# A change to a kernel

A Trainium2 kernel in raw Bass. Each change is traced through the code before it is run; then its result is given, and at the end why.

## The inputs

From the reference program:

~~~python
D_MODEL = 1024
BATCH = 1
SEQ = 256
DEPTH = 1
N_META = 16
BLOCK = 128
PREFIX = BLOCK
N_PAD = PREFIX - N_META
ATT_HEADS = 16
ATT_KV_HEADS = 2
ATT_GROUP = ATT_HEADS // ATT_KV_HEADS
ATT_HEAD_DIM = 64
WINDOW = 128
RET_HEADS = 4
RET_KEY_DIM = 128
RET_VALUE_DIM = 256
ATT_Q_W = ATT_HEADS * ATT_HEAD_DIM
ATT_KV_W = ATT_KV_HEADS * ATT_HEAD_DIM
RET_QK_W = RET_HEADS * RET_KEY_DIM
RET_V_W = RET_HEADS * RET_VALUE_DIM
GATE_W = 2 * D_MODEL
SPLIT_POINTS = (ATT_Q_W,
                ATT_Q_W + ATT_KV_W,
                ATT_Q_W + 2 * ATT_KV_W,
                ATT_Q_W + 2 * ATT_KV_W + RET_QK_W,
                ATT_Q_W + 2 * ATT_KV_W + 2 * RET_QK_W,
                ATT_Q_W + 2 * ATT_KV_W + 2 * RET_QK_W + RET_V_W,
                ATT_Q_W + 2 * ATT_KV_W + 2 * RET_QK_W + 2 * RET_V_W)
IN_WIDTH = ATT_Q_W + 2 * ATT_KV_W + 2 * RET_QK_W + 2 * RET_V_W + GATE_W
N_EXPERTS = 32
TOP_K = 4
D_FF = 1024
SWIGLU_ALPHA = 1.702
SWIGLU_LIMIT = 7.0
EPS = 1e-5
def setup_inputs(seed: int = 0) -> dict:
    key = jax.random.key(seed)
    ks = jax.random.split(key, 20)
    f32 = jnp.float32
    nrm = lambda k, s, sc: jax.random.normal(k, s, f32) * sc
    return {
        "x": nrm(ks[0], (BATCH, SEQ, D_MODEL), 1.0),
        "meta_tokens": nrm(ks[1], (N_META, D_MODEL), 1.0),
        "mix_norm_gain": 1.0 + nrm(ks[2], (DEPTH, D_MODEL), 0.02),
        "w_in": nrm(ks[3], (DEPTH, D_MODEL, IN_WIDTH), D_MODEL ** -0.5),
        "q_norm_gain": 1.0 + nrm(ks[4], (DEPTH, ATT_HEAD_DIM), 0.02),
        "k_norm_gain": 1.0 + nrm(ks[5], (DEPTH, ATT_HEAD_DIM), 0.02),
        "attn_sinks": nrm(ks[6], (DEPTH, ATT_HEADS), 0.5),
        "w_attn_branch": nrm(ks[7], (DEPTH, ATT_Q_W, D_MODEL), ATT_Q_W ** -0.5),
        "w_ret_branch": nrm(ks[8], (DEPTH, RET_V_W, D_MODEL), RET_V_W ** -0.5),
        "w_out": nrm(ks[9], (DEPTH, D_MODEL, D_MODEL), D_MODEL ** -0.5),
        "ffn_norm_gain": 1.0 + nrm(ks[10], (DEPTH, D_MODEL), 0.02),
        "w_router": nrm(ks[11], (DEPTH, D_MODEL, N_EXPERTS), D_MODEL ** -0.5),
        "b_router": nrm(ks[12], (DEPTH, N_EXPERTS), 0.01),
        "w_gate_up": nrm(ks[13], (DEPTH, N_EXPERTS, D_MODEL, 2 * D_FF), D_MODEL ** -0.5),
        "b_gate_up": nrm(ks[14], (DEPTH, N_EXPERTS, 2 * D_FF), 0.01),
        "w_down": nrm(ks[15], (DEPTH, N_EXPERTS, D_FF, D_MODEL), D_FF ** -0.5),
        "b_down": nrm(ks[16], (DEPTH, N_EXPERTS, D_MODEL), 0.01),
    }
def setup_inputs(seed=0):
    import zlib
    import numpy as np
    out = dict(_drawn_inputs(seed))
    spreads = {}
    factors = {'q_norm_gain': 6.981,
     'k_norm_gain': 4.021,
     'b_router': 3.115,
     'b_gate_up': 8.0,
     'b_down': 8.0}
    for name, (base, spread) in spreads.items():
        noise = np.random.default_rng([zlib.crc32(name.encode()), seed]).standard_normal(out[name].shape)
        drawn = base * np.exp(spread * noise) if base else spread * noise
        out[name] = __import__('jax').numpy.asarray(drawn.astype(out[name].dtype))
    for name, factor in factors.items():
        out[name] = (out[name] * factor).astype(out[name].dtype)
    return out
~~~

## The kernel

This version passes the check below. Parts that the changes do not touch are left out, as marked.

~~~python
from contextlib import ExitStack
import numpy as np
import concourse.bass as bass
from concourse import mybir
F32 = mybir.dt.float32
I32 = mybir.dt.int32
U32 = mybir.dt.uint32
ALU = mybir.AluOpType
ACT = mybir.ActivationFunctionType
AX = mybir.AxisListType
P = 128
D = 1024
KC = D // P
META, TOK = 16, 256
ALL = META + TOK
BLK = 128
HEADS, DH = 16, 64
PAIRS = HEADS // 2
RH, RDK, RDV = 4, 128, 256
EXPERTS, TOPK, FF = 32, 4, 1024
EPS = 1e-5
ALPHA, LIMIT = 1.702, 7.0
SLOTS = 12
SPARES, REUSED = 6, 4
UCOL = 256
CAP = 64
B1K, B2K = META + BLK, META + 2 * BLK
SCW = B1K + B2K
MASKED = -1.0e30
UNITS = (["kv"] + ["q"] * 4 + ["rq"] * 2 + ["rk"] * 2 + ["rg"] * 4 + ["ga"] * 2 + ["rv"] * 4
         + ["wa"] * 2 + ["ga", "wa"] * 2 + ["gr", "wr"] * 4 + ["out"] * 4)
NU = len(UNITS)
def chunk_table():
    seen, table = {}, []
    for u in UNITS:
        for half in range(2):
            kind = ("k", "v")[half] if u == "kv" else u
            n = seen.get(kind, 0)
            table.append((kind, n))
            seen[kind] = n + 1
    return table
CHUNKS = chunk_table()
AT = {c: i for i, c in enumerate(CHUNKS)}
CONST_COLS = {}
def _const_layout():
    at = 0
    for name, n in (("ones", P), ("ident", P), ("heads2", P), ("halves", 2), ("eps", 1), ("eps64", 1), ("slopes", 2 * HEADS),
                    ("tri", P), ("iota", TOK), ("alibi", SCW), ("decay", RH * TOK), ("decay_meta", RH * TOK)):
        CONST_COLS[name] = (at, n)
        at += n
    return at
N_CONST = _const_layout()
N_CONST_EARLY = CONST_COLS["tri"][0]
PARAM_COLS = {}
def _param_layout():
    at = 0
    for name, n in (("mix_gain", KC), ("ffn_gain", KC), ("q_gain", 1), ("k_gain", 1), ("sinks", HEADS),
                    ("b_router", EXPERTS), ("w_router", KC * EXPERTS), ("b_gate_up", EXPERTS * 16)):
        PARAM_COLS[name] = (at, n)
        at += n
    return at
N_PARAM = _param_layout()
def constants():
    t = np.zeros((P, N_CONST), np.float64)
    def put(name, a):
        at, n = CONST_COLS[name]
        t[:a.shape[0], at:at + n] = a.reshape(a.shape[0], n)
    p = np.arange(P)
    put("ones", np.ones((P, P)))
    put("ident", np.eye(P))
    put("heads2", (p[:, None] // DH == p[None, :] // DH) * 1.0)
    put("halves", (p[:, None] // DH == np.arange(2)[None]) * 1.0)
    put("eps", np.full((P, 1), EPS))
    put("eps64", np.full((P, 1), DH * EPS))
    slope = 2.0 ** (-8.0 * np.arange(1, HEADS + 1) / HEADS)
    by_pair = np.stack([slope[:PAIRS], slope[PAIRS:]], 1)
    put("slopes", np.broadcast_to(by_pair[None, None], (P, 2, PAIRS, 2)))
    put("tri", (p[:, None] < p[None, :]) * 1.0)
    put("iota", np.broadcast_to(np.arange(TOK)[None], (P, TOK)))
    near = np.where(p[:, None] >= p[None, :], -(p[:, None] - p[None, :]), MASKED)
    far = np.where(p[None, :] > p[:, None], -(BLK + p[:, None] - p[None, :]), MASKED)
    m = np.arange(META)[None]
    put("alibi", np.concatenate([-(META + p[:, None] - m), near, -(META + BLK + p[:, None] - m), far, near], 1))
    gamma = 1.0 - 2.0 ** (-5.0 - np.arange(RH))
    q = np.arange(TOK)
    scale = RDK ** -0.5
    d1 = q[None, :] - p[:, None]
    put("decay", np.where(d1[:, None] >= 0, gamma[None, :, None] ** np.maximum(d1, 0)[:, None], 0.0) * scale)
    dm = META + q[None, :] - np.arange(META)[:, None]
    put("decay_meta", gamma[None, :, None] ** dm[:, None] * scale)
    return t.astype(np.float32)
def build(nc, xT, mix_w, consts, params, b_down, w_gate_up, w_down, out):
    with ExitStack() as ctx:
        def sem(name):
            return ctx.enter_context(nc.semaphore(name))
        ring = ctx.enter_context(nc.sbuf_tensor("ring", [P, SLOTS, 2048], F32))
        arena_bytes = 113280
        arena = ctx.enter_context(nc.sbuf_tensor("arena", [P, arena_bytes // 4], F32))
        cursor = [0]
        def region(cols):
            at = cursor[0]
            cursor[0] += cols
            assert cursor[0] * 4 <= arena_bytes, (cursor[0] * 4, arena_bytes)
            return arena[:, at:at + cols]
        def cut(reg, at, shape, parts=P):
            n = int(np.prod(shape))
            v = reg[0:parts, at:at + n]
            if len(shape) == 2:
                return v.rearrange("p (a b) -> p a b", b=shape[1])
            if len(shape) == 3:
                return v.rearrange("p (a b c) -> p a b c", b=shape[1], c=shape[2])
            return v
        x_sb = cut(region(KC * ALL), 0, (KC, ALL))
        r_u = region(KC * ALL)
        u_sb, u2T = cut(r_u, 0, (KC, ALL)), cut(r_u, 0, (KC, TOK))
        r_q = region(KC * TOK)
        qT, sig_rg, merged = (cut(r_q, 0, (KC, TOK)) for _ in range(3))
# ... lines 118 to 128 left out
        xeT = cut(r_rq, 0, (KC, 2 * CAP))
        rt = 1024
        logits, chosen, wgt, posm = (cut(r_rq, rt + 64 * i, (2, EXPERTS)) for i in range(4))
        top8 = cut(r_rq, rt + 256, (2, 8))
        top8i = cut(r_rq, rt + 272, (2, 8)).bitcast(U32)
        top8f = cut(r_rq, rt + 288, (2, 8))
        neg_top, wsum, wrec = (cut(r_rq, rt + 304 + 2 * i, (2,)) for i in range(3))
        n_max, n_over, n_tmp = (cut(r_rq, rt + 310 + i, (1,)) for i in range(3))
        last_pair_i = cut(r_rq, rt + 314, (1,)).bitcast(I32)
        count = cut(r_rq, rt + 316, (EXPERTS,))
        root_tok, r_tok = (cut(r_rq, rt + 348 + 2 * i, (2,)) for i in range(2))
        wgtT = cut(r_rq, rt + 352, (TOK,), EXPERTS)
        r_rv = region(3 * D)
        kz = cut(r_rv, 0, (2, ALL))
        v_kv = cut(r_rv, 2 * ALL, (2, P))
        v_meta = cut(r_rv, 2 * ALL + 2 * P, (P,), META)
        rv_tok, rv_meta = cut(r_rv, 0, (2, D)), cut(r_rv, 2 * D, (D,), META)
        hsq = cut(r_rv, 0, (KC, TOK))
        gu_raw = cut(r_rv, 0, (16, P))
        r_p = region(2 * 2 * SCW + 4 * BLK + 6 * BLK)
        prob = cut(r_p, 0, (2, 2, SCW))
        probT_meta = cut(r_p, 4 * SCW, (4, BLK), META)
        probT = cut(r_p, 4 * SCW + 4 * BLK, (6, BLK))
        sel, selw, selwT = cut(r_p, 0, (2, 2 * CAP)), cut(r_p, 256, (2, 2 * CAP)), cut(r_p, 512, (TOK,))
        rs, rs_meta = cut(r_p, 0, (RH, 3 * BLK)), cut(r_p, RH * 3 * BLK, (RH, TOK), META)
        r_tmp = region(4 * 2 * TOK)
        tmp, sq = (cut(r_tmp, 1024 * i, (2, 2 * TOK)) for i in range(2))
        r_mix = region(ALL)
        root = region(ALL)
        par = region(N_PARAM)
        b_dn = cut(region(D), 0, (D,), EXPERTS)
        con = region(N_CONST)
        small = region(96)
        q_norm, q_rho, q_slope = (cut(small, 32 * i, (2, PAIRS, 2)) for i in range(3))
        v_tok = region(2)
        hit = r_gate[:, 0:2 * TOPK * EXPERTS].rearrange("p (t r e) -> p t r e", t=2, r=TOPK)
        soft = region(40)
        s_max, s_neg, s_sink, s_esink, s_sum, s_den, s_rec = (cut(soft, 4 * i, (2, 2)) for i in range(7))
        def const(name, parts=P):
            at, n = CONST_COLS[name]
            return con[0:parts, at:at + n]
        at = CONST_COLS["decay"][0]
        spare = (r_att[:, 0:2048], r_rg, r_tmp, con[:, at:at + 2048], r_p[:, 768:768 + 2048], r_u[:, 0:2048])
        assert len(spare) == SPARES
        def param(name):
            at, n = PARAM_COLS[name]
            return par[:, at:at + n]
        ones, ident = const("ones"), const("ident")
        decay = const("decay").rearrange("p (h q) -> p h q", h=RH)
        decay_meta = const("decay_meta", META).rearrange("p (h q) -> p h q", h=RH)
        sinks = param("sinks").rearrange("p (j x) -> p j x", x=2)
        w_rt = param("w_router").rearrange("p (k e) -> p k e", k=KC)
        b_gu = param("b_gate_up").rearrange("p (e c) -> p e c", e=EXPERTS)
        slopes = const("slopes").rearrange("p (b j x) -> p b j x", b=2, x=2)
        ps = ctx.enter_context(nc.psum_tensor("ps", [P, 8, 512], F32))
        PROJ, SCORE, PT_META, PT, PV = 0, 2, 4, 5, 7
        COUNT, WT, LOGIT = 2, 3, 3
        GATE, UP, Y = 0, 2, 4
        y_ps = ps[:, Y:Y + 4, :].rearrange("p b (c t) -> p (b c) t", t=TOK)
        landed = [sem(f"landed{i}") for i in range(SLOTS)]
        spare_landed = [sem(f"spare_landed{i}") for i in range(SPARES)]
        x_in = [sem("x_in0"), sem("x_in1")]
        early_in, params_in, late_in, bdown_in = sem("early_in"), sem("params_in"), sem("late_in"), sem("bdown_in")
        gained = sem("gained")
        squared = sem("squared")
        mix_stat = sem("mix_stat")
        mix_root = sem("mix_root")
        mix_r = sem("mix_r")
        zeros_set = sem("zeros_set")
        proj_done, proj_read = sem("proj_done"), sem("proj_read")
        k_sq, k_stat, k_root = sem("k_sq"), sem("k_stat"), sem("k_root")
        k_ready, v_turned, v_ready = sem("k_ready"), sem("v_turned"), sem("v_ready")
        q_sq, q_stat, q_root, q_ready = sem("q_sq"), sem("q_stat"), sem("q_root"), sem("q_ready")
        scored, score_read, biased = sem("scored"), sem("score_read"), sem("biased")
        exped, prob_ready = sem("exped"), sem("prob_ready")
        turned, turn_read, att_done, att_read = sem("turned"), sem("turn_read"), sem("att_done"), sem("att_read")
        sig_done = sem("sig_done")
        rv_turned, rv_read = sem("rv_turned"), sem("rv_read")
        rscored, rscore_read = sem("rscored"), sem("rscore_read")
        ret_done, ret_sq, ret_stat, ret_root, ret_ready = (sem("ret_done"), sem("ret_sq"), sem("ret_stat"),
                                                          sem("ret_root"), sem("ret_ready"))
        gate_sig = sem("gate_sig")
        h_sq, h_root, h_r, u2_ready = sem("h_sq"), sem("h_root"), sem("h_r"), sem("u2_ready")
        u2_turned, u2tok_ready = sem("u2_turned"), sem("u2tok_ready")
        logit_done, top_ready, route_exp = sem("logit_done"), sem("top_ready"), sem("route_exp")
        chosen_ready, counted, pairs_ready = sem("chosen_ready"), sem("counted"), sem("pairs_ready")
        wgt_ready, wgt_turned, wgtT_ready = sem("wgt_ready"), sem("wgt_turned"), sem("wgtT_ready")
        sel_ready, selw_ready = sem("sel_ready"), sem("selw_ready")
        units_used, first_half = sem("units_used"), sem("first_half")
        gathered, xe_ready = sem("gathered"), sem("xe_ready")
        raw_copied, gu_turned, gate_read = sem("raw_copied"), sem("gu_turned"), sem("gate_read")
        up_biased, gate_ready = sem("up_biased"), sem("gate_ready")
        sig_ready, act_ready, eout_ready = sem("sig_ready"), sem("act_ready"), sem("eout_ready")
        selw_turned, selwT_ready = sem("selw_turned"), sem("selwT_ready")
        summed, final_ready, stored = sem("summed"), sem("final_ready"), sem("stored")
        vec_step = sem("vec_step")
        def unit_place(n, q):
            pair_no = n if isinstance(n, int) else None
            if pair_no == 0 and SLOTS <= q < SLOTS + SPARES:
                return spare[q - SLOTS], spare_landed[q - SLOTS], 16
            if pair_no == 1 and 6 <= q < 6 + REUSED:
                i = SPARES - REUSED + q - 6
                return spare[i], spare_landed[i], 32
            if pair_no == 0 and q < SLOTS:
                skipped = 0
            elif pair_no == 0 or (pair_no == 1 and q < 6):
                skipped = SPARES
            else:
                skipped = SPARES + REUSED
            turn_no = NU + q - skipped
            return ring[:, turn_no % SLOTS], landed[turn_no % SLOTS], 32 * n + 16 * (turn_no // SLOTS + 1)
        block = ctx.enter_context(nc.Block())
        @block.sync
        def _(sp):
# ... lines 243 to 248 left out
            def pair_units(n, lap):
                pair_no = n if isinstance(n, int) else None
                for q in range(24):
                    j, x = divmod(q, 2)
                    if pair_no is None:
                        place, arrived, _ = unit_place(2, q)
                    else:
                        place, arrived, _ = unit_place(n, q)
                    if pair_no == 0 and q < SLOTS:
                        sp.wait_ge(proj_done, 2 * (NU + q - SLOTS + 1))
                    elif pair_no == 0 and q < SLOTS + SPARES:
                        if q == SLOTS + SPARES - 1:
                            sp.wait_ge(u2_turned, 2)
                    elif pair_no == 0 or (pair_no == 1 and q < 6):
                        sp.wait_ge(units_used, 24 * n + q - SLOTS - SPARES + 1)
                    elif pair_no == 1 and q < 6 + REUSED + SLOTS:
                        sp.wait_ge(units_used, 24 * n + q - SLOTS - REUSED + 1)
                    else:
# ... lines 267 to 290 left out
        def _(pool):
            for n, v in enumerate((kz[DH:P, 0, :], kz[0:DH, 1, :])):
                if n >= 1:
                    pool.wait_ge(zeros_set, n)
                nc.gpsimd.memset(v, 0.0).then_inc(zeros_set, 1)
        @block.tensor
        def _(pe):
            mm, turn = nc.tensor.matmul, nc.tensor.transpose
            def project(c):
                kind, i = CHUNKS[c]
                unit, half = divmod(c, 2)
                if half == 0:
                    pe.wait_ge(landed[unit % SLOTS], 16 * (unit // SLOTS + 1))
                if c >= 2:
                    pe.wait_ge(proj_read, c - 1)
                if kind == "wa" and i == 0:
                    pe.wait_ge(att_read, PAIRS)
                if kind == "wr" and i == 0:
                    pe.wait_ge(ret_ready, RH)
                if kind == "out" and i == 0:
                    pe.wait_ge(proj_read, c)
                w = ring[:, unit % SLOTS].rearrange("p (k n) -> p k n", k=KC)
                for k in range(KC):
                    if kind == "wa":
                        rhs = attT[:, k]
                    elif kind == "wr":
                        rhs = rgT[:, k]
                    elif kind == "out":
                        rhs = merged[:, k]
                    elif kind in ("k", "v", "rk", "rv"):
                        rhs = u_sb[:, k]
                    else:
                        rhs = u_sb[:, k, META:ALL]
                    last = mm(ps[:, PROJ + half, 0:rhs.shape[-1]], w[:, k, half * P:(half + 1) * P], rhs,
                              start=(k == 0), stop=(k == KC - 1))
                last.then_inc(proj_done, 1)
            def mix_stats():
                for k in range(KC):
                    if k % 4 == 0:
                        pe.wait_ge(squared, k // 4 + 1)
                    last = mm(ps[:, SCORE, 0:ALL], ones, xsq[:, k], start=(k == 0), stop=(k == KC - 1))
                last.then_inc(mix_stat, 1)
            def mix_stats_by_token():
                for b in range(2):
                    for k in range(KC):
                        last = mm(ps[:, PV, 32 + b:33 + b], xsq[:, k, META + b * BLK:META + (b + 1) * BLK],
                                  ones[:, 0:1], start=(k == 0), stop=(k == KC - 1))
                last.then_inc(mix_stat, 1)
            def q_stats(j):
                pe.wait_ge(q_sq, j + 1)
                if j == 0:
                    pe.wait_ge(mix_root, 2)
                for b in range(2):
                    at = b * HEADS + 2 * j
                    last = mm(ps[:, PV, at:at + 2], sq[:, j % 2, b * BLK:(b + 1) * BLK], const("halves"),
                              start=True, stop=True)
                last.then_inc(q_stat, 1)
            def scores(j):
                if j == 0:
                    pe.wait_ge(q_ready, 1)
                    pe.wait_ge(k_ready, 2)
                    pe.wait_ge(zeros_set, 2)
                else:
                    pe.wait_ge(score_read, j)
                for x in range(2):
                    mm(ps[:, SCORE + x, 0:B1K], qT[:, j, 0:BLK], kz[:, x, 0:B1K], start=True, stop=True)
                    last = mm(ps[:, SCORE + x, B1K:SCW], qT[:, j, BLK:TOK], kz[:, x, :], start=True, stop=True)
                last.then_inc(scored, 1)
            def turn_probs(j):
                pe.wait_ge(prob_ready, j + 1)
                if j >= 1:
                    pe.wait_ge(turn_read, j)
                for x in range(2):
                    p_x = prob[:, j % 2, x]
                    for b, at in ((0, 0), (1, B1K)):
                        turn(ps[0:META, PT_META, (2 * b + x) * BLK:(2 * b + x + 1) * BLK], p_x[:, at:at + META], ident)
                    for c, at in enumerate((META, B1K + META, B1K + META + BLK)):
                        last = turn(ps[:, PT + x, c * BLK:(c + 1) * BLK], p_x[:, at:at + BLK], ident)
                last.then_inc(turned, 1)
# ... lines 370 to 386 left out
            def turn_value(i):
                bank = PT_META + i % 2
                pe.wait_ge(proj_read, AT[("rv", i)] + 1)
                if i >= 2:
                    pe.wait_ge(rv_read, i - 1)
                t = tmp[:, i % 2]
                turn(ps[0:META, bank, 0:P], t[:, 0:META], ident)
                turn(ps[:, bank, P:2 * P], t[:, META:META + BLK], ident)
                turn(ps[:, bank, 2 * P:3 * P], t[:, META + BLK:ALL], ident).then_inc(rv_turned, 1)
            def ret_scores(h):
                if h == 0:
                    pe.wait_ge(score_read, PAIRS)
                else:
                    pe.wait_ge(rscore_read, h)
                q = rqT[:, h]
                mm(ps[:, SCORE, 0:TOK], rkT[:, h, META:META + BLK], q, start=True, stop=True)
                mm(ps[:, SCORE, TOK:TOK + BLK], rkT[:, h, META + BLK:ALL], q[:, BLK:TOK], start=True, stop=True)
                mm(ps[0:META, SCORE + 1, 0:TOK], rkT[:, h, 0:META], q, start=True, stop=True).then_inc(rscored, 1)
            def ret_bank(h):
                return (SCORE, SCORE + 1, PT + 1, PV)[h]
            def retain(h):
                pe.wait_ge(rscore_read, RH)
                pe.wait_ge(rv_read, 2 * RH)
                bank = ret_bank(h)
                for v in range(2):
                    f = slice((2 * h + v) * P, (2 * h + v + 1) * P)
                    o = ps[:, bank, v * TOK:(v + 1) * TOK]
                    mm(o, rv_meta[:, f], rs_meta[:, h], start=True, stop=False, skip_group_check=True)
                    mm(o, rv_tok[:, 0, f], rs[:, h, 0:TOK], start=False, stop=False, skip_group_check=True)
                    last = mm(o[:, BLK:TOK], rv_tok[:, 1, f], rs[:, h, TOK:TOK + BLK], start=False, stop=True,
                              skip_group_check=True)
                last.then_inc(ret_done, 1)
            def ret_stats(h):
                pe.wait_ge(ret_sq, h + 1)
                bank = PT_META + h % 2
                if h >= 2:
                    pe.wait_ge(ret_root, h - 1)
                for v in range(2):
                    last = mm(ps[:, bank, 0:TOK], ones, sq[:, h % 2, v * TOK:(v + 1) * TOK], start=(v == 0), stop=(v == 1))
                last.then_inc(ret_stat, 1)
            pe.wait_ge(early_in, 16)
# ... lines 428 to 433 left out
            pe.wait_ge(k_sq, 1)
            mm(ps[:, PT + 1, 0:ALL], const("heads2"), sq[:, 0, 0:ALL], start=True, stop=True).then_inc(k_stat, 1)
            pe.wait_ge(proj_read, AT[("v", 0)] + 1)
            turn(ps[0:META, PT_META, 0:P], tmp[:, 1, 0:META], ident)
            turn(ps[:, PT, 0:P], tmp[:, 1, META:META + BLK], ident)
            turn(ps[:, PT, P:2 * P], tmp[:, 1, META + BLK:ALL], ident).then_inc(v_turned, 1)
            for j in range(PAIRS):
                project(AT[("q", j)] + 1)
# ... lines 442 to 460 left out
                turn_value(2 * h)
            project(AT[("wa", 0)])
            turn_value(2 * RH - 1)
            project(AT[("wa", 1)])
            retain(0)
            retain(1)
            project(AT[("wa", 2)])
            ret_stats(0)
            retain(2)
            project(AT[("wa", 3)])
            ret_stats(1)
            retain(3)
            project(AT[("ga", 4)])
            ret_stats(2)
            project(AT[("ga", 5)])
            ret_stats(3)
            for c in range(AT[("ga", 5)] + 1, AT[("out", 0)]):
                project(c)
            def route(k):
                pe.wait_ge(u2_ready, k + 1)
                pe.wait_ge(h_sq, k + 1)
                for t in range(2):
                    block_t = slice(t * P, (t + 1) * P)
                    mm(ps[:, LOGIT, t * EXPERTS:(t + 1) * EXPERTS], u2T[:, k, block_t], w_rt[:, k],
                       start=(k == 0 and t == 0), stop=(k == KC - 1), skip_group_check=True)
                    at = 2 * EXPERTS + t
                    last = mm(ps[:, LOGIT, at:at + 1], hsq[:, k, block_t], ones[:, 0:1],
                              start=False, stop=(k == KC - 1), skip_group_check=True)
                last.then_inc(logit_done, 1)
            for k in range(KC):
                project(AT[("out", k)])
                if k >= 1:
                    route(k - 1)
            route(KC - 1)
            for t in range(2):
                for k in range(KC):
                    last = turn(ps[:, Y + 2 * t + k // 4, (k % 4) * P:(k % 4 + 1) * P], u2T[:, k, t * P:(t + 1) * P], ident)
                last.then_inc(u2_turned, 1)
            pe.wait_ge(chosen_ready, 1)
            mm(ps[:, COUNT, 0:EXPERTS], const("tri"), chosen[:, 0], start=True, stop=True)
            mm(ps[:, COUNT, EXPERTS:2 * EXPERTS], ones, chosen[:, 0], start=True, stop=False)
            mm(ps[:, COUNT, EXPERTS:2 * EXPERTS], const("tri"), chosen[:, 1], start=False, stop=True)
            mm(ps[:, COUNT, 2 * EXPERTS:3 * EXPERTS], ones, chosen[:, 0], start=True, stop=False)
            mm(ps[:, COUNT, 2 * EXPERTS:3 * EXPERTS], ones, chosen[:, 1], start=False, stop=True).then_inc(counted, 1)
            def gather():
                for k in range(KC):
                    o = ps[:, GATE + k // 4, (k % 4) * P:(k % 4 + 1) * P]
                    for t in range(2):
                        last = mm(o, u2tok[:, t, k * P:(k + 1) * P], sel[:, t], start=(t == 0), stop=(t == 1))
                last.then_inc(gathered, 1)
            def unit_landed(n, q):
                place, arrived, value = unit_place(n, q)
                pe.wait_ge(arrived, value)
                return place
            def gate_up(n):
                pe.wait_ge(xe_ready, n + 1)
                if not (isinstance(n, int) and n == 0):
                    pe.wait_ge(eout_ready, 2 * n)
                    pe.wait_ge(selwT_ready, n)
                for q in range(16):
                    j, x = divmod(q, 2)
                    w, half = unit_landed(n, q), slice(x * CAP, (x + 1) * CAP)
                    for b in range(4):
                        last = mm(ps[half, GATE + b], xeT[:, j, half], w[:, b * 512:(b + 1) * 512],
                                  start=(j == 0), stop=(j == 7))
                    last.then_inc(units_used, 1)
            def turn_hidden(n):
                pe.wait_ge(raw_copied, 2 * n + 2)
                for c in range(16):
                    last = turn(ps[:, GATE + c // 4, (c % 4) * P:(c % 4 + 1) * P], gu_raw[:, c], ident)
                last.then_inc(gu_turned, 1)
            def turn_weighted(n, last_pair):
                pe.wait_ge(selw_ready, n + 1)
                if last_pair:
                    pe.wait_ge(gate_read, n + 1)
                else:
                    pe.wait_ge(xe_ready, n + 2)
                for t in range(2):
                    last = turn(ps[:, GATE, t * P:(t + 1) * P], selw[:, t], ident)
                last.then_inc(selw_turned, 1)
            def down(n, last_pair):
                pe.wait_ge(act_ready, n + 1)
                for q in range(16, 24):
                    if q == 22:
                        turn_weighted(n, last_pair)
                    j, x = divmod(q, 2)
                    w, half = unit_landed(n, q), slice(x * CAP, (x + 1) * CAP)
                    for b in range(2):
                        for f in range(2):
                            k = 2 * (j - 8) + f
                            last = mm(ps[half, UP + b], e_act[:, k, half],
                                      w[:, f * D + b * 512:f * D + (b + 1) * 512], start=(k == 0), stop=(k == 7))
                        if q == 23 and b == 0:
                            last.then_inc(first_half, 1)
                    last.then_inc(units_used, 1)
            def add_back(c0, c1):
                for c in range(c0, c1):
                    last = mm(y_ps[:, c], e_out[:, c * P:(c + 1) * P], selwT, start=False, stop=False,
                              skip_group_check=True)
                return last
            def start_output(c0, c1):
                pe.wait_ge(bdown_in, 16)
                for c in range(c0, c1):
                    mm(y_ps[:, c], b_dn[:, c * P:(c + 1) * P], wgtT, start=(c % 2 == 0), stop=False,
                       skip_group_check=True)
            def pair(n, first, last_pair):
# ... lines 567 to 600 left out
        def _(act):
            A = nc.scalar.activation
# ... lines 603 to 610 left out
            act.wait_ge(mix_stat, 1)
            A(root, ps[:, SCORE, 0:ALL], ACT.Sqrt, bias=const("eps"), scale=1.0 / D).then_inc(mix_root, 1)
            act.wait_ge(params_in, 16)
            act.wait_ge(proj_read, 1)
            A(sq[:, 0, 0:ALL], tmp[:, 0, 0:ALL], ACT.Square).then_inc(k_sq, 1)
            def query(j):
                c = AT[("q", j)]
                act.wait_ge(proj_done, c + 1)
                if j >= 2:
                    act.wait_ge(q_stat, j - 1)
                if j == 0:
                    act.wait_ge(k_stat, 1)
                A(sq[:, j % 2, 0:TOK], ps[:, PROJ + c % 2, 0:TOK], ACT.Square).then_inc(q_sq, 1)
                act.wait_ge(proj_read, c)
                A(qT[:, j], ps[:, PROJ + c % 2, 0:TOK], ACT.Copy, scale=param("q_gain")).then_inc(proj_read, 1)
            act.wait_ge(mix_stat, 2)
            A(v_tok, ps[:, PV, 32:34], ACT.Copy, scale=1.0 / D).then_inc(mix_root, 1)
            query(0)
            act.wait_ge(mix_r, 1)
            A(root, ps[:, PT + 1, 0:ALL], ACT.Sqrt, bias=const("eps"), scale=1.0 / DH).then_inc(k_root, 1)
            act.wait_ge(v_turned, 1)
            A(v_meta, ps[0:META, PT_META, 0:P], ACT.Copy)
            A(v_kv, ps[:, PT, 0:2 * P].rearrange("p (c f) -> p c f", c=2), ACT.Copy).then_inc(v_ready, 1)
            for j in range(1, PAIRS):
                query(j)
            act.wait_ge(q_stat, PAIRS)
            act.wait_ge(mix_r, 2)
            for b in range(2):
                A(q_norm[:, b], ps[:, PV, b * HEADS:(b + 1) * HEADS].rearrange("p (j x) -> p j x", x=2), ACT.Sqrt,
                  bias=v_tok[:, b:b + 1]).then_inc(q_root, 1)
            for i in range(PAIRS + 1):
                if i > 0:
                    j = i - 1
                    act.wait_ge(turned, j + 1)
                    if j >= 1:
                        act.wait_ge(att_done, j)
                    A(probT_meta, ps[0:META, PT_META].rearrange("p (a b) -> p a b", b=BLK), ACT.Copy)
                    A(probT.rearrange("p (x c) q -> p x (c q)", x=2), ps[:, PT:PT + 2, 0:3 * BLK],
                      ACT.Copy).then_inc(turn_read, 1)
                if i < PAIRS:
                    act.wait_ge(biased, i + 1)
                    for x in range(2):
                        for b, (lo, hi) in enumerate(((0, B1K), (B1K, SCW))):
                            v = prob[:, i % 2, x, lo:hi]
                            A(v, v, ACT.Exp, bias=s_neg[:, b, x:x + 1], scale=q_rho[:, b, i, x:x + 1],
                              accum_out=s_sum[:, b, x:x + 1])
                    A(s_esink, s_sink, ACT.Exp).then_inc(exped, 1)
                if i > 0:
                    act.wait_ge(att_done, i)
                    A(attT[:, i - 1], ps[:, PV, 0:TOK], ACT.Copy).then_inc(att_read, 1)
            act.wait_ge(proj_read, AT[("ga", 3)] + 1)
            for h in range(RH):
                A(sig_rg[:, 2 * h:2 * h + 2], rgT[:, 2 * h:2 * h + 2], ACT.Sigmoid).then_inc(sig_done, 1)
            A(gate_sb, gate_sb, ACT.Sigmoid).then_inc(gate_sig, 4)
            def value_read(i):
                act.wait_ge(rv_turned, i + 1)
                bank = PT_META + i % 2
                f = slice(i * P, (i + 1) * P)
                A(rv_meta[:, f], ps[0:META, bank, 0:P], ACT.Copy)
                A(rv_tok[:, :, f], ps[:, bank, P:3 * P].rearrange("p (c f) -> p c f", c=2), ACT.Copy).then_inc(rv_read, 1)
            for i in range(2 * RH):
                value_read(i)
            def ret_bank(h):
                return (SCORE, SCORE + 1, PT + 1, PV)[h]
            def ret_square(h):
                act.wait_ge(ret_done, h + 1)
                if h >= 2:
                    act.wait_ge(ret_stat, h - 1)
                A(sq[:, h % 2], ps[:, ret_bank(h)], ACT.Square).then_inc(ret_sq, 1)
            def ret_sqrt(h):
                act.wait_ge(ret_stat, h + 1)
                if h >= 1:
                    act.wait_ge(ret_ready, h)
                A(root[:, 0:TOK], ps[:, PT_META + h % 2, 0:TOK], ACT.Sqrt, bias=const("eps"),
                  scale=1.0 / RDV).then_inc(ret_root, 1)
            ret_square(0)
            ret_square(1)
            ret_sqrt(0)
            ret_square(2)
            ret_sqrt(1)
            ret_square(3)
            ret_sqrt(2)
            ret_sqrt(3)
            for kind in ("ga", "gr"):
                for i in range(4 if kind == "ga" else 0, KC):
                    act.wait_ge(proj_read, AT[(kind, i)] + 1)
                    A(gate_sb[:, i % 4], gate_sb[:, i % 4], ACT.Sigmoid).then_inc(gate_sig, 1)
            for k in range(KC):
                act.wait_ge(proj_read, AT[("out", k)] + 1)
                A(hsq[:, k], x_sb[:, k, META:ALL], ACT.Square).then_inc(h_sq, 1)
            act.wait_ge(logit_done, KC)
            A(root_tok, ps[:, LOGIT, 2 * EXPERTS:2 * EXPERTS + 2], ACT.Sqrt, bias=const("eps"),
              scale=1.0 / D).then_inc(h_root, 1)
            act.wait_ge(top_ready, 1)
            for t in range(2):
                A(wgt[:, t], logits[:, t], ACT.Exp, bias=neg_top[:, t:t + 1]).then_inc(route_exp, 1)
            act.wait_ge(h_r, 1)
            for t in range(2):
                act.wait_ge(u2_turned, t + 1)
                A(u2tok[:, t].rearrange("p (b f) -> p b f", b=2), ps[:, Y + 2 * t:Y + 2 * t + 2], ACT.Copy,
                  scale=r_tok[:, t:t + 1]).then_inc(u2tok_ready, 1)
            act.wait_ge(wgt_turned, 1)
            A(wgtT, ps[0:EXPERTS, WT, 0:TOK], ACT.Copy).then_inc(wgtT_ready, 1)
            def pair(n):
                act.wait_ge(units_used, 24 * n + 16)
                A(gu_raw[:, 0:8].rearrange("p (b c) f -> p b (c f)", b=2), ps[:, GATE:GATE + 2],
                  ACT.Copy).then_inc(raw_copied, 1)
                act.wait_ge(gate_ready, n + 1)
                A(e_sig, e_gate, ACT.Sigmoid, scale=ALPHA).then_inc(sig_ready, 1)
                act.wait_ge(selw_turned, n + 1)
                A(selwT, ps[:, GATE, 0:TOK], ACT.Copy).then_inc(selwT_ready, 1)
                act.wait_ge(first_half, n + 1)
                A(e_out[:, 0:512], ps[:, UP], ACT.Copy).then_inc(eout_ready, 1)
                act.wait_ge(units_used, 24 * n + 24)
                A(e_out[:, 512:D], ps[:, UP + 1], ACT.Copy).then_inc(eout_ready, 1)
            act.wait_ge(pairs_ready, 1)
            final = act.value_load(last_pair_i[0:1, :], min_val=15, max_val=63)
# ... lines 728 to 730 left out
        def _(dve):
            V = nc.vector
            steps = [0]
            def link(ins):
                steps[0] += 1
                ins.then_inc(vec_step, 1)
                dve.wait_ge(vec_step, steps[0])
            dve.wait_ge(params_in, 16)
            for h in range(2):
                dve.wait_ge(x_in[h], 16)
                for k in range(4 * h, 4 * h + 4):
                    last = V.tensor_scalar(u_sb[:, k], x_sb[:, k], param("mix_gain")[:, k:k + 1], None, ALU.mult)
                last.then_inc(gained, 1)
            dve.wait_ge(mix_root, 1)
            V.reciprocal(r_mix, root).then_inc(mix_r, 1)
            dve.wait_ge(mix_r, 1)
            def evict(c, dst):
                n = dst.shape[-1]
                dve.wait_ge(proj_done, c + 1)
                V.tensor_tensor(dst, ps[:, PROJ + c % 2, 0:n], r_mix[:, ALL - n:ALL], ALU.mult).then_inc(proj_read, 1)
            evict(0, tmp[:, 0, 0:ALL])
            evict(1, tmp[:, 1, 0:ALL])
# ... lines 753 to 756 left out
            for x in range(2):
                f = slice(x * DH, (x + 1) * DH)
                V.scalar_tensor_tensor(kz[f, x], tmp[f, 0, 0:ALL], param("k_gain")[f], root[f], ALU.mult,
                                       ALU.mult).then_inc(k_ready, 1)
# ... lines 761 to 764 left out
            dve.wait_ge(late_in, 16)
            link(V.tensor_tensor(q_slope, q_norm, slopes, ALU.mult))
            def place_of(c):
                kind, i = CHUNKS[c]
                return {"rq": rqT, "rk": rkT, "rg": rgT, "ga": gate_sb}[kind][:, i]
# ... lines 770 to 787 left out
            def normalise(i):
                dve.wait_ge(exped, i + 1)
                link(V.tensor_tensor(s_den, s_sum, s_esink, ALU.add))
                link(V.reciprocal(s_rec, s_den))
                for x in range(2):
                    for b, (lo, hi) in enumerate(((0, B1K), (B1K, SCW))):
                        v = prob[:, i % 2, x, lo:hi]
                        last = V.tensor_scalar(v, v, s_rec[:, b, x:x + 1], None, ALU.mult)
                last.then_inc(prob_ready, 1)
# ... lines 797 to 824 left out
            def ret_out(h):
                bank = (SCORE, SCORE + 1, PT + 1, PV)[h]
                dve.wait_ge(ret_root, h + 1)
                rr = tmp[:, 0, 0:TOK]
                link(V.reciprocal(rr, root[:, 0:TOK]))
                g = rgT[:, 2 * h:2 * h + 2]
                link(V.tensor_tensor(g, g, rr.rearrange("p (o t) -> p o t", o=1).to_broadcast([P, 2, TOK]), ALU.mult))
                V.tensor_tensor(g, g, ps[:, bank].rearrange("p (v t) -> p v t", v=2), ALU.mult).then_inc(ret_ready, 1)
            def merge(c):
                kind, i = CHUNKS[c]
                b = ps[:, PROJ + c % 2, 0:TOK]
                if kind in ("ga", "gr"):
                    if i >= 4 or kind == "gr":
# ... lines 838 to 848 left out
                elif kind == "out":
                    dve.wait_ge(proj_done, c + 1)
                    h = x_sb[:, i, META:ALL]
                    V.tensor_tensor(h, h, b, ALU.add).then_inc(proj_read, 1)
                    dve.wait_ge(proj_read, c + 1)
                    V.tensor_scalar(u2T[:, i], h, param("ffn_gain")[:, i:i + 1], None, ALU.mult).then_inc(u2_ready, 1)
            for c in range(AT[("wa", 0)], len(CHUNKS)):
                merge(c)
                if c == AT[("wa", 3)]:
                    ret_out(0)
                if c == AT[("ga", 4)]:
                    ret_out(1)
                if c == AT[("ga", 5)]:
                    ret_out(2)
                if c == AT[("ga", 5)] + 1:
                    ret_out(3)
            dve.wait_ge(h_root, 1)
            V.reciprocal(r_tok, root_tok).then_inc(h_r, 1)
            dve.wait_ge(h_r, 1)
            for t in range(2):
                last = V.scalar_tensor_tensor(logits[:, t], ps[:, LOGIT, t * EXPERTS:(t + 1) * EXPERTS], r_tok[:, t:t + 1],
                                              param("b_router"), ALU.mult, ALU.add)
            link(last)
            for t in range(2):
                last = V.max(top8[:, t], logits[:, t])
            link(last)
            V.tensor_scalar(neg_top, top8[:, :, 0], -1.0, None, ALU.mult).then_inc(top_ready, 1)
            for t in range(2):
                last = V.max_index(top8i[:, t], top8[:, t], logits[:, t])
            link(last)
            link(V.tensor_copy(top8f, top8i))
            i32 = const("iota")[:, 0:EXPERTS].rearrange("p (a b e) -> p a b e", a=1, b=1)
            link(V.tensor_tensor(hit, i32.to_broadcast([P, 2, TOPK, EXPERTS]),
                                 top8f[:, :, 0:TOPK].rearrange("p t (r o) -> p t r o", o=1).to_broadcast(
                                     [P, 2, TOPK, EXPERTS]), ALU.is_equal))
            link(V.tensor_tensor(hit[:, :, 0:2], hit[:, :, 0:2], hit[:, :, 2:4], ALU.add))
            V.tensor_tensor(chosen, hit[:, :, 0], hit[:, :, 1], ALU.add).then_inc(chosen_ready, 1)
            dve.wait_ge(chosen_ready, 1)
            dve.wait_ge(route_exp, 2)
            link(V.tensor_tensor(wgt, wgt, chosen, ALU.mult))
            link(V.tensor_reduce(wsum, wgt, AX.X, ALU.add))
            dve.wait_ge(counted, 1)
            pos = ps[:, COUNT, 0:2 * EXPERTS].rearrange("p (t e) -> p t e", t=2)
            link(V.scalar_tensor_tensor(posm, pos, 1.0, chosen, ALU.add, ALU.mult))
            V.tensor_copy(count, ps[:, COUNT, 2 * EXPERTS:3 * EXPERTS])
            link(V.tensor_scalar(posm, posm, -1.0, None, ALU.add))
            def select(lap, rnd):
                place = posm[:, :, bass.ds(2 * lap, 2)]
                col = const("iota")[:, bass.ds(CAP * rnd, CAP)]
                V.tensor_tensor(sel.rearrange("p t (x s) -> p t x s", x=2),
                                col.rearrange("p (a b s) -> p a b s", a=1, b=1).to_broadcast([P, 2, 2, CAP]),
                                place.rearrange("p t (x o) -> p t x o", o=1).to_broadcast([P, 2, 2, CAP]),
                                ALU.is_equal).then_inc(sel_ready, 1)
            def weigh(n, lap):
                w = wgt[:, :, bass.ds(2 * lap, 2)]
                dve.wait_ge(sel_ready, n + 1)
                V.tensor_tensor(selw.rearrange("p t (x s) -> p t x s", x=2), sel.rearrange("p t (x s) -> p t x s", x=2),
                                w.rearrange("p t (x o) -> p t x o", o=1).to_broadcast([P, 2, 2, CAP]),
                                ALU.mult).then_inc(selw_ready, 1)
            def columns_read(n):
                dve.wait_ge(gathered, n + 1)
                V.tensor_copy(xeT.rearrange("p (b c) s -> p b (c s)", b=2), ps[:, GATE:GATE + 2]).then_inc(xe_ready, 1)
            def hidden(n, lap):
                def link(ins, k):
                    ins.then_inc(vec_step, 1)
                    dve.wait_ge(vec_step, 2 * n + step0 + k)
                def biased(out, bank, half, sem_read, sem_value):
                    for b in range(2):
                        at = 8 * half + 4 * b
                        bias = b_gu[:, bass.ds(2 * lap, 2), at:at + 4].rearrange("p x (k s) -> p k x s", s=1)
                        last = V.tensor_tensor(out[:, 4 * b:4 * b + 4].rearrange("p k (x s) -> p k x s", x=2),
                                               ps[:, bank + b].rearrange("p (k x s) -> p k x s", k=4, x=2),
                                               bias.to_broadcast([P, 4, 2, CAP]), ALU.add)
                    last.then_inc(sem_read, 1)
                    dve.wait_ge(sem_read, sem_value)
# ... lines 924 to 927 left out
                biased(e_gate, GATE, 0, gate_read, n + 1)
                V.tensor_scalar(e_gate, e_gate, LIMIT, None, ALU.min).then_inc(gate_ready, 1)
                biased(e_up, UP, 1, up_biased, n + 1)
                link(V.tensor_scalar(e_up, e_up, LIMIT, -LIMIT, ALU.min, ALU.max), 1)
# ... lines 932 to 934 left out
            def pair(n, lap, next_lap, next_rnd, first, last_pair):
                if not first:
                    dve.wait_ge(selw_turned, n)
                weigh(n, lap)
                if not last_pair:
                    dve.wait_ge(selw_ready, n + 1)
                    select(next_lap, next_rnd)
                hidden(n, lap)
                if not last_pair:
                    columns_read(n + 1)
            select(0, 0)
            link(V.reciprocal(wrec, wsum))
            V.tensor_scalar(wgt[:, 0], wgt[:, 0], wrec[:, 0:1], None, ALU.mult)
            V.tensor_scalar(wgt[:, 1], wgt[:, 1], wrec[:, 1:2], None, ALU.mult).then_inc(wgt_ready, 1)
            link(V.tensor_reduce(n_max, count, AX.X, ALU.max))
            link(V.tensor_scalar(n_over, n_max, float(CAP), 16.0, ALU.is_gt, ALU.mult))
            for r in (2, 3):
                link(V.tensor_scalar(n_tmp, n_max, float(r * CAP), 16.0, ALU.is_gt, ALU.mult))
                link(V.tensor_tensor(n_over, n_over, n_tmp, ALU.add))
            V.tensor_scalar(last_pair_i, n_over, 15.0, None, ALU.add).then_inc(pairs_ready, 1)
            step0 = steps[0]
            columns_read(0)
# ... lines 957 to 976 left out
    def columns(kind, i):
        if kind == "q":
            return np.concatenate([i * DH + a, (i + PAIRS) * DH + a])
        return base[kind] + i * P + np.arange(P)
    return columns
def kernel(**inputs):
# ... lines 983 to 997 left out
    def by_feature(v):
        return v.reshape(KC, P).T
    params = np.concatenate([
        by_feature(a["mix_norm_gain"][0]), by_feature(a["ffn_norm_gain"][0]),
        np.tile(a["q_norm_gain"][0], 2)[:, None], np.tile(a["k_norm_gain"][0], 2)[:, None],
# ... lines 1003 to 1012 left out
    args = [nc.dram_tensor(f"in_{k}", v.shape, F32, kind="ExternalInput").ap() for k, v in arrays.items()]
    out = nc.dram_tensor("out", (P, KC, TOK), F32, kind="ExternalOutput").ap()
# ... lines 1015 to 1019 left out
~~~

## The check

Each version is built for the chip and then run in the instruction-level simulator with its race detector on. The run must end, and the outputs must be finite and agree with the reference within bounds. A version can fail by a data race, a semaphore race, a deadlock, NaN or inf, wrong values, a read of memory that it has not written, or a refusal by the build. The simulator fills memory that was never written with NaN and refuses most reads of bytes that still belong to an earlier tile.

## Change 1, to the kernel above

~~~diff
--- before.py
+++ after.py
@@ -44,7 +44,7 @@
 CONST_COLS = {}
 def _const_layout():
     at = 0
-    for name, n in (("ones", P), ("ident", P), ("heads2", P), ("halves", 2), ("eps", 1), ("eps64", 1), ("slopes", 2 * HEADS),
+    for name, n in (("ones", P), ("ident", P), ("heads2", P), ("halves", 2), ("eps", 1), ("eps64", 1), ("slopes", 2 * HEADS), ("fold", EXPERTS),
                     ("tri", P), ("iota", TOK), ("alibi", SCW), ("decay", RH * TOK), ("decay_meta", RH * TOK)):
         CONST_COLS[name] = (at, n)
         at += n
@@ -75,6 +75,7 @@
     slope = 2.0 ** (-8.0 * np.arange(1, HEADS + 1) / HEADS)
     by_pair = np.stack([slope[:PAIRS], slope[PAIRS:]], 1)
     put("slopes", np.broadcast_to(by_pair[None, None], (P, 2, PAIRS, 2)))
+    put("fold", (p[:, None] % EXPERTS == np.arange(EXPERTS)[None]) * 1.0)
     put("tri", (p[:, None] < p[None, :]) * 1.0)
     put("iota", np.broadcast_to(np.arange(TOK)[None], (P, TOK)))
     near = np.where(p[:, None] >= p[None, :], -(p[:, None] - p[None, :]), MASKED)
@@ -144,6 +145,7 @@
         v_meta = cut(r_rv, 2 * ALL + 2 * P, (P,), META)
         rv_tok, rv_meta = cut(r_rv, 0, (2, D)), cut(r_rv, 2 * D, (D,), META)
         hsq = cut(r_rv, 0, (KC, TOK))
+        part_sq, part_logit = (cut(r_rv, KC * TOK + i * TOK, (TOK,)) for i in range(2))
         gu_raw = cut(r_rv, 0, (16, P))
         r_p = region(2 * 2 * SCW + 4 * BLK + 6 * BLK)
         prob = cut(r_p, 0, (2, 2, SCW))
@@ -184,6 +186,7 @@
         PROJ, SCORE, PT_META, PT, PV = 0, 2, 4, 5, 7
         COUNT, WT, LOGIT = 2, 3, 3
         GATE, UP, Y = 0, 2, 4
+        folded, folded_sq = ps[:, COUNT, TOK:TOK + 2 * EXPERTS], ps[:, PROJ, 0:2]
         y_ps = ps[:, Y:Y + 4, :].rearrange("p b (c t) -> p (b c) t", t=TOK)
         landed = [sem(f"landed{i}") for i in range(SLOTS)]
         spare_landed = [sem(f"spare_landed{i}") for i in range(SPARES)]
@@ -210,6 +213,7 @@
         gate_sig = sem("gate_sig")
         h_sq, h_root, h_r, u2_ready = sem("h_sq"), sem("h_root"), sem("h_r"), sem("u2_ready")
         u2_turned, u2tok_ready = sem("u2_turned"), sem("u2tok_ready")
+        parts_read, h_folded, logit_folded = sem("parts_read"), sem("h_folded"), sem("logit_folded")
         logit_done, top_ready, route_exp = sem("logit_done"), sem("top_ready"), sem("route_exp")
         chosen_ready, counted, pairs_ready = sem("chosen_ready"), sem("counted"), sem("pairs_ready")
         wgt_ready, wgt_turned, wgtT_ready = sem("wgt_ready"), sem("wgt_turned"), sem("wgtT_ready")
@@ -476,26 +480,36 @@
             ret_stats(3)
             for c in range(AT[("ga", 5)] + 1, AT[("out", 0)]):
                 project(c)
-            def route(k):
-                pe.wait_ge(u2_ready, k + 1)
-                pe.wait_ge(h_sq, k + 1)
-                for t in range(2):
-                    block_t = slice(t * P, (t + 1) * P)
-                    mm(ps[:, LOGIT, t * EXPERTS:(t + 1) * EXPERTS], u2T[:, k, block_t], w_rt[:, k],
-                       start=(k == 0 and t == 0), stop=(k == KC - 1), skip_group_check=True)
-                    at = 2 * EXPERTS + t
-                    last = mm(ps[:, LOGIT, at:at + 1], hsq[:, k, block_t], ones[:, 0:1],
-                              start=False, stop=(k == KC - 1), skip_group_check=True)
-                last.then_inc(logit_done, 1)
+            def route(g):
+                pe.wait_ge(u2_ready, 4 * g + 4)
+                for i in range(4):
+                    mm(ps[EXPERTS * i:EXPERTS * (i + 1), LOGIT, 0:TOK], w_rt[:, 4 * g + i], u2T[:, 4 * g + i],
+                       start=(g == 0), stop=(g == 1), skip_group_check=True)
+                pe.wait_ge(h_sq, 4 * g + 4)
+                for i in range(4):
+                    last = mm(ps[EXPERTS * i:EXPERTS * (i + 1), LOGIT, TOK:2 * TOK], ones[:, 0:EXPERTS], hsq[:, 4 * g + i],
+                              start=False, stop=(g == 1), skip_group_check=True)
+                return last
             for k in range(KC):
                 project(AT[("out", k)])
-                if k >= 1:
-                    route(k - 1)
-            route(KC - 1)
+                if k == 5:
+                    route(0)
+            route(1).then_inc(logit_done, 1)
             for t in range(2):
                 for k in range(KC):
                     last = turn(ps[:, Y + 2 * t + k // 4, (k % 4) * P:(k % 4 + 1) * P], u2T[:, k, t * P:(t + 1) * P], ident)
                 last.then_inc(u2_turned, 1)
+            fold = const("fold")
+            pe.wait_ge(parts_read, 1)
+            for t in range(2):
+                last = mm(folded_sq[:, t:t + 1], part_sq[:, t * P:(t + 1) * P], fold[:, 0:1],
+                          start=True, stop=True)
+            last.then_inc(h_folded, 1)
+            pe.wait_ge(parts_read, 2)
+            for t in range(2):
+                last = mm(folded[:, t * EXPERTS:(t + 1) * EXPERTS], part_logit[:, t * P:(t + 1) * P], fold,
+                          start=True, stop=True)
+            last.then_inc(logit_folded, 1)
             pe.wait_ge(chosen_ready, 1)
             mm(ps[:, COUNT, 0:EXPERTS], const("tri"), chosen[:, 0], start=True, stop=True)
             mm(ps[:, COUNT, EXPERTS:2 * EXPERTS], ones, chosen[:, 0], start=True, stop=False)
@@ -698,8 +712,12 @@
             for k in range(KC):
                 act.wait_ge(proj_read, AT[("out", k)] + 1)
                 A(hsq[:, k], x_sb[:, k, META:ALL], ACT.Square).then_inc(h_sq, 1)
-            act.wait_ge(logit_done, KC)
-            A(root_tok, ps[:, LOGIT, 2 * EXPERTS:2 * EXPERTS + 2], ACT.Sqrt, bias=const("eps"),
+            act.wait_ge(logit_done, 1)
+            A(part_sq, ps[:, LOGIT, TOK:2 * TOK], ACT.Copy).then_inc(parts_read, 1)
+            act.wait_ge(parts_read, 1)
+            A(part_logit, ps[:, LOGIT, 0:TOK], ACT.Copy).then_inc(parts_read, 1)
+            act.wait_ge(h_folded, 1)
+            A(root_tok, folded_sq, ACT.Sqrt, bias=const("eps"),
               scale=1.0 / D).then_inc(h_root, 1)
             act.wait_ge(top_ready, 1)
             for t in range(2):
@@ -865,8 +883,9 @@
             dve.wait_ge(h_root, 1)
             V.reciprocal(r_tok, root_tok).then_inc(h_r, 1)
             dve.wait_ge(h_r, 1)
+            dve.wait_ge(logit_folded, 1)
             for t in range(2):
-                last = V.scalar_tensor_tensor(logits[:, t], ps[:, LOGIT, t * EXPERTS:(t + 1) * EXPERTS], r_tok[:, t:t + 1],
+                last = V.scalar_tensor_tensor(logits[:, t], folded[:, t * EXPERTS:(t + 1) * EXPERTS], r_tok[:, t:t + 1],
                                               param("b_router"), ALU.mult, ALU.add)
             link(last)
             for t in range(2):
~~~

### Trace

1. Hunks in order.
- Layout: `("fold", EXPERTS)` goes in before `tri`; `con` grows by 32 columns, and the offsets of `tri` to `decay_meta` move by 32.
- `put("fold", ...)`: 1 where p % 32 equals the column.
- `part_sq`, `part_logit`: `r_rv` columns 2048:2304 and 2304:2560.
- `folded`: bank 2, columns 256:320. `folded_sq`: bank 0, columns 0:2.
- Semaphores `parts_read`, `h_folded`, `logit_folded`.
- PE: `route(g)` runs twice, writing bank 3 by quadrant; `logit_done` now ends at 1; two folding blocks follow the u2 transposes.
- ACT: two copies out of bank 3, then the Sqrt reads `folded_sq`.
- DVE: an added wait, and `logits` reads `folded`.

2. Layout. Is `fold` loaded before PE reads it? `N_CONST_EARLY = CONST_COLS["tri"][0]` goes from 420-32=388... Summing: ones, ident and heads2 give 384, halves 2, eps 1, eps64 1, slopes 32, which is 420; with fold it is 452. `fold` therefore lies in the early part. The DMA lines are left out, but that name exists to bound the early load, and PE starts with `pe.wait_ge(early_in, 16)`. The spare over `decay` takes its offset from `CONST_COLS["decay"][0]`, so it moves too and never covers `fold`.

3. Space. Does the arena still hold 128 more bytes per partition? The arena has 28320 columns. Printed regions after the change: x 2176, r_u 2176, r_q 2048, r_rv 3072, r_p 1664+512+768=2944, r_tmp 2048, r_mix and root 544, par 834, b_dn 1024, con 3300, small 96, v_tok 2, soft 40, in all 20304. That leaves 8016 for the regions in lines left out (`r_att`, `r_rg`, `r_gate`, `r_rq`). Their views suggest 2048, 2048, 1024 and about 2112 (1024 for rqT, 1088 for rkT), or 7232, which would leave room. The exact total cannot be formed. The arena allocation itself does not grow, so only the `region` assert could fail. This stays a small open risk.

4. `route(0)`: shapes. `w_rt[:, i]` is [128, 32] stationary, `u2T[:, i]` is [128, 256] moving, and the output is `ps[32i:32i+32, 3, 0:256]`. For i=3 the start is partition 96, with 32 columns of the array. The Trainium skill (TensorE) takes the column tile from the output's start partition, at 0/32/64/96, so the operand is legal. The two halves of the bank hold 512 fp32, exactly 2 KiB.

5. Do the start flags clear another quadrant's sum? For g=0, each i issues one `start=True` into its own quadrant. The skill's PSUM page says that `first_mm` clears the whole bank times the quadrants written, so i=1 leaves quadrant 0 alone. The `hsq` matmuls use `start=False` on columns 256:512. Their bits were just cleared by the same quadrant's logit matmul, so they overwrite, whatever was in bank 3 from `ret_bank(1)`. For g=1 all eight use `start=False` on set bits and add. All four column tiles share one row tile, since K is 128, so the row-tile conflict does not arise. Quadrant i then holds chunks i and 4+i, and every partition and column of bank 3 is written.

6. Waits of `route`. `route(0)` comes after `project(out 5)` and waits for `u2_ready` 4 and `h_sq` 4. These come from out 0..3, whose projections were issued earlier. `project(out 5)` needs `proj_read` of out 3, which DVE gives. `route(1)` needs 8 and 8, after out 7 is issued. No cycle. Is bank 3 free? Its old reader is `ret_out(1)`, before the out merges on DVE, and `u2_ready` 4 follows them. The ACT square of that bank is before the `h_sq` increments on ACT. Closed by the two waits.

7. `logit_done`: one increment, from the last matmul of `route(1)`; ACT waits for 1. The skill says that matmuls complete in program order, so this covers all sixteen. Its only printed waiter was changed with it.

8. Copies. `part_sq` is [128, 256] from bank 3 columns 256:512; `part_logit` from 0:256. Who else owns `r_rv` 2048:2560? `rv_meta` starts at `2 * D` = 2048 on 16 partitions. It was last read by `retain(3)`, which increments `ret_done`, and ACT waits for it in `ret_square(3)` long before. `hsq` and `gu_raw` end at column 2048. The spares do not use `r_rv`. Regions named before `r_rv` cannot overlap it. No collision.

9. `parts_read`: could the second copy meet PE's first wait out of order? ACT waits for `parts_read` 1 before issuing the second copy, so value 1 can only mean `part_sq`, and 2 means both.

10. Fold of squares. `part_sq[:, t*128:(t+1)*128]` transposed times `fold[:, 0:1]` gives [128, 1], summing partitions 0, 32, 64 and 96. Each row of a quadrant holds the same sum because the stationary operand is `ones[:, 0:EXPERTS]`, so picking one row per quadrant gives the sum over all eight chunks. With t=1 `start=True` clears bits, not the data of column 0. Bank 0: its last reader is the evict of out 6 (an even chunk), before `u2_ready` 7, and PE waited for 8. PE writes bank 0 while ACT copies from bank 3: different banks.

11. Fold of logits. `part_logit` block transposed times `fold` [128, 32] gives [128 tokens, 32 experts], summed over the four quadrants. This matches the old layout. Bank 2 held `ret_bank(0)`, read by `ret_out(0)` before; no reader remains. ACT's Sqrt reads bank 0 meanwhile.

12. DVE. `h_r`, then `logit_folded` 1, then the two `scalar_tensor_tensor` ops: one PSUM tensor input each, `r_tok` as the pointer scalar, `b_router` from SBUF. Legal. Could the count matmuls (bank 2, columns 0:96) clash with this read? They wait for `chosen_ready`, which DVE raises after `link(last)` has waited for the logits. The start flags there clear bits only.

13. Cross waits. PE waits for `parts_read`, ACT for `logit_done` and `h_folded`, DVE for `h_root` and `logit_folded`; then PE waits for `chosen_ready`. Each awaits work issued earlier. ACT's `u2tok` copies wait for `u2_turned`, raised before the fold blocks. A later gather writes bank 0; its lines of `pair` are left out. It needs `u2tok`, which ACT writes after the Sqrt, through `h_r`. The weight transposes into bank 3 (`WT`) follow PE's wait for `parts_read` 2.

14. Weighing. No ordering or value fault was found. The riskiest new access is the write of `folded_sq` into bank 0; `pe.wait_ge(u2_ready, 4 * g + 4)` with g=1 closes it. Behind it stands the per-quadrant clearing in bank 3, closed by the PSUM rule. The unformed arena total and the partition-96 output are the remaining doubts, both about the build. The forecast is a pass.

Verdict before the run: it passes the check (chance of passing: 85 in 100).

### Result

The version passed the check. It also gave the right result on a Trainium2 chip.

## Why change 1 passed

A near version failed with a data race:

~~~text
PsumBankConflict: PSUM bank conflict (core 0): Activation READ(ps) and the earlier PE WRITE(ps) both use PSUM bank 2, partitions 0-31, and nothing orders them: the earlier instruction is PE instruction #932 and engine Activation is only synchronized with PE instructions through #930.
Prior Instruction I-1781 :  PE Matmult out=[dt.float32@ps_set+1312:[[4096, 128], [1, 32]]] in=[dt.float32@arena_set+24646:[[28320, 128], [1, 32]], dt.float32@arena_set+16192:[[28320, 128], [1, 128]]] start_tensor_calc=True stop_tensor_calc=True tile_size=(128, 128) tile_position=(0, 0)  update:S[logit_folded]++1
[cut]
~~~

From that version to this one:

~~~diff
--- before.py
+++ after.py
@@ -187,5 +187,5 @@
         COUNT, WT, LOGIT = 2, 3, 3
         GATE, UP, Y = 0, 2, 4
-        folded = ps[:, COUNT, TOK:TOK + 2 * EXPERTS + 2]
+        folded, folded_sq = ps[:, COUNT, TOK:TOK + 2 * EXPERTS], ps[:, PROJ, 0:2]
         y_ps = ps[:, Y:Y + 4, :].rearrange("p b (c t) -> p (b c) t", t=TOK)
         landed = [sem(f"landed{i}") for i in range(SLOTS)]
@@ -503,5 +503,5 @@
             pe.wait_ge(parts_read, 1)
             for t in range(2):
-                last = mm(folded[:, 2 * EXPERTS + t:2 * EXPERTS + t + 1], part_sq[:, t * P:(t + 1) * P], fold[:, 0:1],
+                last = mm(folded_sq[:, t:t + 1], part_sq[:, t * P:(t + 1) * P], fold[:, 0:1],
                           start=True, stop=True)
             last.then_inc(h_folded, 1)
@@ -718,5 +718,5 @@
             A(part_logit, ps[:, LOGIT, 0:TOK], ACT.Copy).then_inc(parts_read, 1)
             act.wait_ge(h_folded, 1)
-            A(root_tok, folded[:, 2 * EXPERTS:2 * EXPERTS + 2], ACT.Sqrt, bias=const("eps"),
+            A(root_tok, folded_sq, ACT.Sqrt, bias=const("eps"),
               scale=1.0 / D).then_inc(h_root, 1)
             act.wait_ge(top_ready, 1)
~~~

The easiest place to break is the overlap of ACT's Sqrt with PE's logit fold. PE raises `h_folded`, then waits only for `pe.wait_ge(parts_read, 2)`, which ACT raises before it waits for `h_folded`. So PE may write `folded` while ACT reads the square sums, and no semaphore orders the two.

`folded, folded_sq = ps[:, COUNT, TOK:TOK + 2 * EXPERTS], ps[:, PROJ, 0:2]` makes this safe: the Sqrt reads bank 0 while PE writes bank 2. Bank 0 is free by then, since PE has waited for `u2_ready` 8.

The near version kept the square sums in bank 2, in the last two columns of `folded`. Its message names PE #932, writing `ps_set+1312` (2*512 + 256 + 32, the t=1 logit fold) and raising `logit_folded`, against an Activation read of bank 2 with PE known only through #930. The reader is the Sqrt, the only Activation read that the repair moves off bank 2; #930 is likely the matmul that raises `h_folded`. Disjoint columns did not help. The message names bank 2 and partitions 0-31, which is one quadrant, and the Trainium skill's page on PSUM states the rule per bank and quadrant: two engines there together collide.

The trace in hindsight. The forecast was right. Step 11 decided it: the logit fold writes bank 2, "ACT's Sqrt reads bank 0 meanwhile". Step 14 ranks the write into bank 0, closed by `u2_ready`, as riskiest; the near run shows the read beside the next fold was the sharper risk.

Step 2 is false in "goes from 420-32=388": the old `N_CONST_EARLY` is 420 and the new one 452, as its own next sum gives. Step 3's estimate "7232" from left-out lines is short: the near message puts `fold` at 24646, so `con` starts at 24226, the left-out regions hold 7360 and the total is 27664 of 28320. Step 6 leans on the `h_sq` wait for ACT's square of bank 3, but the logit matmuls of `route(0)` write that bank before this wait; `pe.wait_ge(ret_sq, h + 1)` in `ret_stats(1)` already orders them.

The result settles the space door and the output at partition 96. Step 2's early load and step 13's `pair` waits rested on left-out lines.

To carry over. When a change makes TensorE fold two results in turn while another engine reads the first, check which semaphore orders that read with the second write; if none does, add such a wait or put the two results in different PSUM banks or quadrants, since disjoint columns of one bank and quadrant still conflict.
